# Stick-breaking attention: full-height low-half query tiles kept for the whole layer, with one fewer row-scale buffer

A Trainium2 kernel in Tile, reviewed for correctness before it was run.

## The reference

~~~python
import jax, jax.numpy as jnp
from jax import lax
import numpy as np
D_MODEL = 1024
BATCH = 1
SEQ = 1024
DEPTH = 2
MIX_WIDTH = D_MODEL
POOL_WIDTH = D_MODEL // 4
SG_WIDTH = D_MODEL // 4
SB_WIDTH = D_MODEL // 2
POOL_WINDOWS = (2, 4, 8, 16)
N_POOL_GROUPS = len(POOL_WINDOWS)
POOL_GW = POOL_WIDTH // N_POOL_GROUPS
CHUNK = 128
SG_HEADS = 4
SG_HD = SG_WIDTH // SG_HEADS
SB_HD = 64
SB_HEADS = SB_WIDTH // SB_HD
Q_BLOCK = 128
IN_COLS = POOL_WIDTH + 2 * SG_WIDTH + 3 * SB_WIDTH
D_FF = 4 * D_MODEL
EPS = 1e-6
kernel_name = "hybrid_pool_sgmlp_stickbreak_block"
def rms_norm(x, g):
    xf = x.astype(jnp.float32)
    y = xf * lax.rsqrt(jnp.mean(xf * xf, axis=-1, keepdims=True) + EPS)
    return (y * g.astype(jnp.float32)).astype(x.dtype)
def pool_mixer(h, w_grp, scale):
    B, S, _ = h.shape
    hf = h.astype(jnp.float32)
    cs = jnp.cumsum(hf, axis=1)
    t = jnp.arange(S)
    pooled = []
    for gi, w in enumerate(POOL_WINDOWS):
        c = cs[..., gi * POOL_GW:(gi + 1) * POOL_GW]
        lag = jnp.pad(c, ((0, 0), (w, 0), (0, 0)))[:, :S]
        cnt = jnp.minimum(t + 1, w).astype(jnp.float32)[None, :, None]
        pooled.append((c - lag) / cnt)
    d = (jnp.concatenate(pooled, axis=-1) - hf).astype(h.dtype)
    d = d.reshape(B, S, N_POOL_GROUPS, POOL_GW)
    y = jnp.einsum('bsgc,gcd->bsgd', d, w_grp).reshape(B, S, POOL_WIDTH)
    return y * scale
def spatial_gate(z, g_norm, w_s, b_s):
    B, S, _ = z.shape
    u, v = z[..., :SG_WIDTH], z[..., SG_WIDTH:]
    v = rms_norm(v, g_norm)
    v = v.reshape(B, S // CHUNK, CHUNK, SG_HEADS, SG_HD)
    mask = jnp.tril(jnp.ones((CHUNK, CHUNK), dtype=w_s.dtype))
    sv = jnp.einsum('hts,bnshc->bnthc', w_s * mask, v)
    sv = sv + b_s.T[None, None, :, :, None]
    return u * sv.reshape(B, S, SG_WIDTH)
def stick_breaking_attention(q, k, v):
    B, S, _ = q.shape
    nb = S // Q_BLOCK
    q = q.reshape(B, S, SB_HEADS, SB_HD).transpose(0, 2, 1, 3)
    k = k.reshape(B, S, SB_HEADS, SB_HD).transpose(0, 2, 1, 3)
    v = v.reshape(B, S, SB_HEADS, SB_HD).transpose(0, 2, 1, 3)
    qb = q.reshape(B, SB_HEADS, nb, Q_BLOCK, SB_HD).transpose(2, 0, 1, 3, 4)
    inv_sqrt_d = 1.0 / np.sqrt(SB_HD).astype(np.float32)
    tk = jnp.arange(S)
    def block(args):
        i, qi = args
        z = jnp.einsum('bhqd,bhkd->bhqk', qi, k).astype(jnp.float32) * inv_sqrt_d
        tq = i * Q_BLOCK + jnp.arange(Q_BLOCK)
        causal = (tk[None, :] < tq[:, None])[None, None]
        log_beta = jax.nn.log_sigmoid(z)
        log_1m = jnp.where(causal, jax.nn.log_sigmoid(-z), 0.0)
        after = lax.cumsum(log_1m, axis=3, reverse=True) - log_1m
        a = jnp.where(causal, jnp.exp(log_beta + after), 0.0)
        return jnp.einsum('bhqk,bhkd->bhqd', a.astype(v.dtype), v)
    out = lax.map(block, (jnp.arange(nb), qb))
    return out.transpose(1, 0, 3, 2, 4).reshape(B, S, SB_WIDTH)
def setup_inputs(seed: int = 0) -> dict:
    key = jax.random.key(seed)
    ks = jax.random.split(key, 16)
    f32 = jnp.float32
    nrm = lambda k, shape, s: jax.random.normal(k, shape, f32) * s
    return {
        "x": jax.random.normal(ks[0], (BATCH, SEQ, D_MODEL), f32),
        "norm1": 1.0 + nrm(ks[1], (DEPTH, D_MODEL), 0.02),
        "w_in": nrm(ks[2], (DEPTH, D_MODEL, IN_COLS), D_MODEL ** -0.5),
        "pool_w": nrm(ks[3], (DEPTH, N_POOL_GROUPS, POOL_GW, POOL_GW), POOL_GW ** -0.5),
        "pool_scale": 1.0 + nrm(ks[4], (DEPTH, POOL_WIDTH), 0.02),
        "sg_norm": 1.0 + nrm(ks[5], (DEPTH, SG_WIDTH), 0.02),
        "sg_w": nrm(ks[6], (DEPTH, SG_HEADS, CHUNK, CHUNK), 0.5 * CHUNK ** -0.5),
        "sg_b": 1.0 + nrm(ks[7], (DEPTH, SG_HEADS, CHUNK), 0.1),
        "w_out": nrm(ks[8], (DEPTH, MIX_WIDTH, D_MODEL), MIX_WIDTH ** -0.5),
        "norm2": 1.0 + nrm(ks[9], (DEPTH, D_MODEL), 0.02),
        "w_up": nrm(ks[10], (DEPTH, D_MODEL, D_FF), D_MODEL ** -0.5),
        "w_down": nrm(ks[11], (DEPTH, D_FF, D_MODEL), 0.5 * D_FF ** -0.5),
        "final_norm": 1.0 + nrm(ks[12], (D_MODEL,), 0.02),
    }
def reference(x, norm1, w_in, pool_w, pool_scale, sg_norm, sg_w, sg_b, w_out, norm2, w_up, w_down, final_norm):
    c1 = POOL_WIDTH
    c2 = c1 + 2 * SG_WIDTH
    c3 = c2 + SB_WIDTH
    c4 = c3 + SB_WIDTH
    for l in range(DEPTH):
        h = rms_norm(x, norm1[l])
        proj = h @ w_in[l]
        a_in, b_in = proj[..., :c1], proj[..., c1:c2]
        q, k, v = proj[..., c2:c3], proj[..., c3:c4], proj[..., c4:]
        ya = pool_mixer(a_in, pool_w[l], pool_scale[l])
        yb = spatial_gate(jax.nn.gelu(b_in), sg_norm[l], sg_w[l], sg_b[l])
        yc = stick_breaking_attention(q, k, v)
        x = x + jnp.concatenate([ya, yb, yc], axis=-1) @ w_out[l]
        h = rms_norm(x, norm2[l])
        x = x + jnp.square(jax.nn.relu(h @ w_up[l])) @ w_down[l]
    return rms_norm(x, final_norm)
_drawn_inputs = setup_inputs
def setup_inputs(seed=0):
    import zlib
    import numpy as np
    out = dict(_drawn_inputs(seed))
    spreads = {}
    factors = {'norm1': 3.154, 'pool_scale': 6.15, 'sg_norm': 8.0, 'norm2': 4.087, 'final_norm': 2.892}
    for name, (base, spread) in spreads.items():
        noise = np.random.default_rng([zlib.crc32(name.encode()), seed]).standard_normal(out[name].shape)
        drawn = base * np.exp(spread * noise) if base else spread * noise
        out[name] = __import__('jax').numpy.asarray(drawn.astype(out[name].dtype))
    for name, factor in factors.items():
        out[name] = (out[name] * factor).astype(out[name].dtype)
    return out
~~~

## The kernel before

This version passed the check below.

~~~python
from contextlib import ExitStack
import concourse.bass as bass
import concourse.tile as tile
from concourse import mybir
from concourse.masks import make_identity
F32 = mybir.dt.float32
F32R = mybir.dt.float32r
AF = mybir.ActivationFunctionType
ALU = mybir.AluOpType
PSUM = bass.MemoryType.PSUM
NOSYNC = mybir.DependencyClass.NoSync
P = 128
S = 1024
D = 1024
KT = D // P
CH = 512
NB = S // P
DEPTH = 2
NFT = 32
GRP = 4
NS = 4
NA = 8
NBIG = 4
BLK = (15, 11, 7, 3)
POOL_STEPS = 8
POOL_FROM = 22
PACED = 24
W_EARLY = 400
EVAC_EARLY = 400
TAIL = ((1, 0, 512), (0, 0, 256), (0, 256, 256))
OUT_POOL = (2, 5, 6)
EPS = 1e-6
WINDOWS = ((2, 4), (8, 16))
PADW = 16
GELU_A = 0.044715
GELU_B = 1.5957691216057308
ISQ = 0.125
C_N1 = 0
C_N2 = C_N1 + DEPTH * KT
C_NF = C_N2 + DEPTH * KT
C_PS = C_NF + KT
C_IC = C_PS + DEPTH * 2
C_END = C_IC + 2 * PADW
def trunk_kernel(tc, xT, w_in, w_out, w_up, w_down, pool_w, sgw, sgb, sgn, cst, outT):
    nc = tc.nc
    with ExitStack() as ctx:
        per = ctx.enter_context(tc.tile_pool(name="per", bufs=1))
        pps = ctx.enter_context(tc.tile_pool(name="pps", bufs=1, space=PSUM))
        ident = per.tile([P, P], F32, name="ident")
        make_identity(nc, ident)
        ones = per.tile([P, 2], F32, name="ones")
        nc.vector.memset(ones, 1.0)
        mhalf = per.tile([P, 4], F32, name="mhalf")
        nc.vector.memset(mhalf, -0.5)
        warm = per.tile([P, 2], F32, name="warm")
        nc.scalar.activation(warm, ones, AF.Sigmoid)
        cs = per.tile([P, C_END], F32, name="cs")
        nc.sync.dma_start(cs, cst)
        uid = [0]
        def nm(s):
            uid[0] += 1
            return f"{s}_{uid[0]}"
        def t512(tag, bufs, dt=F32, pool=None):
            return (pool or per).tile([P, CH], dt, tag=tag, name=nm(tag), bufs=bufs)
        def tmp():
            return t512("tmp", 4)
        def psj():
            return pps.tile([P, CH], F32, tag="pj", name=nm("pj"), bufs=2)
        misc = [None]
        def psm():
            return misc[0]()
        xh, xl, rbc, rst = {}, {}, {}, {}
        acc = {}
        def early(n):
            return tc.high_priority(offset=n)
        def split(hi, lo, src):
            nc.scalar.copy(hi, src)
            nc.vector.tensor_sub(lo, src, hi.bitcast(F32))
        def put_x(k, c, src, gain):
            g = cs[:, gain + k : gain + k + 1]
            h = t512("xh", 16, F32R)
            nc.scalar.activation(h, src, AF.Copy, scale=g)
            lo = t512("xl", 16, F32R)
            nc.vector.scalar_tensor_tensor(
                out=lo, in0=src, scalar=g, in1=h.bitcast(F32), op0=ALU.mult, op1=ALU.subtract
            )
            xh[k, c], xl[k, c] = h, lo
        def add_sq(k, c, src, two=None):
            if k == 0:
                acc[c] = []
            new = len(acc[c]) <= int(two is not None)
            if new:
                acc[c].append(t512("th", 2, F32, two) if acc[c] else t512("rbc", 3))
            a = acc[c][k % len(acc[c])]
            sq = a if new else tmp()
            if two is None or k % 2:
                nc.scalar.activation(sq, src, AF.Square)
            else:
                nc.gpsimd.tensor_mul(sq, src, src)
            if not new:
                (nc.vector if two is not None and k % 2 else nc.gpsimd).tensor_add(a, a, sq)
        def rms_col(c):
            rst[c] = inv_rms([[a[:, b * P : (b + 1) * P] for a in acc[c]] for b in range(4)])
        def inv_rms(blocks):
            ps = psm()
            n = len(blocks)
            for b, parts in enumerate(blocks):
                for i, a in enumerate(parts):
                    nc.tensor.matmul(ps[:, 2 * b : 2 * b + 2], a, ones, start=i == 0, stop=i == len(parts) - 1)
            r = per.tile([P, 4], F32, tag="rst", name=nm("rst"), bufs=4)
            nc.vector.tensor_scalar(
                out=r[:, 0:n], in0=ps[:, 0 : 2 * n].rearrange("p (b two) -> p b two", two=2)[:, :, 0],
                scalar1=1.0 / D, scalar2=EPS, op0=ALU.mult, op1=ALU.add,
            )
            nc.gpsimd.tensor_tensor(out=r[:, 0:n], in0=r[:, 0:n], in1=mhalf[:, 0:n], op=ALU.pow)
            return r
        def rms_row(c):
            rbc[c] = bcast(rst[c], 4)
        def bcast(r, n):
            pb = psm()
            for b in range(n):
                nc.tensor.matmul(pb[:, b * P : (b + 1) * P], r[:, b : b + 1].broadcast_to([P, P]), ident, start=True, stop=True)
            bc = t512("rbc", 3)
            nc.scalar.copy(bc[:, 0 : n * P], pb[:, 0 : n * P])
            return bc
        def rms(*cs_):
            for c in cs_:
                rms_col(c)
            for c in cs_:
                rms_row(c)
        def load_w(src, pool=None, tag="w", bufs=2):
            raw = per.tile([P, D], F32, tag="raw", name=nm("raw"), bufs=2)
            pool = pool or per
            h = pool.tile([P, D], F32R, tag=tag + "h", name=nm(tag + "h"), bufs=bufs)
            lo = pool.tile([P, D], F32R, tag=tag + "l", name=nm(tag + "l"), bufs=bufs)
            nc.sync.dma_start(raw, src)
            with early(W_EARLY):
                split(h, lo, raw)
            return h, lo
        pace = []
        def mm3(ps, wx, first, last):
            n = len(wx)
            for i, ((ah, al), (bh, bl)) in enumerate(wx):
                mm = nc.tensor.matmul(ps, ah, bh, start=first and i == 0, stop=False)
                if pace and first and i == 0:
                    tc.add_manual_dep(
                        mm.ins, pace.pop(), mybir.DependencyInfo(NOSYNC, mybir.DependencyReason.DATA), reason="pace"
                    )
                nc.tensor.matmul(ps, ah, bl, start=False, stop=False)
                nc.tensor.matmul(ps, al, bh, start=False, stop=last and i == n - 1)
        def proj(w, c, bank=None):
            ps = (bank or psj)()
            mm3(
                ps,
                [((w[0][:, k * P : (k + 1) * P], w[1][:, k * P : (k + 1) * P]), (xh[k, c], xl[k, c])) for k in range(KT)],
                True, True,
            )
            return ps
        def proj_tok(w2, c, o, out):
            for k in range(KT):
                xs_ = tuple(t[k, c][:, o * P : (o + 1) * P] for t in (xh, xl))
                ws_ = tuple(t[:, (k % 4) * 256 : (k % 4 + 1) * 256] for t in w2[k // 4])
                mm3(out, [(xs_, ws_)], k == 0, k == KT - 1)
        def tok_steps(w2, start, evac):
            bank = []
            def step(c, o):
                if o == 0:
                    start(c)
                if o % 2 == 0:
                    bank.append(psj())
                out = bank[-1][:, (o % 2) * 256 : (o % 2) * 256 + 256]
                proj_tok(w2, c, o, out)
                with early(EVAC_EARLY):
                    evac(c, o, out)
                if (c, o) == (0, 3):
                    prefetch()
            return [lambda c=c, o=o: step(c, o) for c in (1, 0) for o in range(4)]
        xd = ctx.enter_context(tc.tile_pool(name="xd", bufs=1, space=bass.MemoryType.DRAM))
        xres = {}
        for k in range(KT):
            for c in (1, 0):
                xres[0, k, c] = xT[k * P : (k + 1) * P, c * CH : (c + 1) * CH]
                xres[1, k, c] = xd.tile([P, CH], F32, tag=f"xd{k}{c}", name=f"xd_{k}_{c}")
        order = []
        for l in range(DEPTH):
            order += [w_in[l, i] for i in (4, 0, 12, 13, 5, 1, 6, 2, 14, 15, 7, 3, 8, 9, 16, 17, 10, 11)]
            order += [w_out[l, i] for i in (4, 5, 6, 7, 0, 1, 2, 3)]
            order += [w_up[l, i] for i in range(NFT)]
        ready = []
        def prefetch():
            if order:
                ready.append(load_w(order.pop(0)))
        def next_w(ahead=True):
            if not ready:
                prefetch()
            w = ready.pop(0)
            if ahead:
                prefetch()
            return w
        def next_two():
            return [next_w(False), next_w(False)]
        for l in range(DEPTH):
            yp = tc.tile_pool(name=f"yp{l}", bufs=1, side="right", reuse_waits="tile")
            yp_ = yp.__enter__()
            yatt, pa, xg, xu = {}, [], {}, {}
            arp = tc.tile_pool(name=f"ar{l}", bufs=1, side="right", reuse_waits="tile")
            ar = arp.__enter__()
            with (
                tc.tile_pool(name=f"at{l}", bufs=1, reuse_waits="tile") as at,
                tc.tile_pool(name=f"ap{l}", bufs=1, space=PSUM, reuse_waits="tile") as ap,
            ):
                misc[0] = lambda: ap.tile([P, CH], F32, tag="t", name=nm("t"), bufs=2)
                v2, kx, qh, ql = {}, {}, {}, {}
                HI = (slice(0, 64), slice(64, 128))
                LO = (slice(64, 128), slice(0, 64))
                def v_steps(hf):
                    w2 = []
                    def start(c):
                        if not w2:
                            w2.extend(next_two())
                        for pr in (2 * hf, 2 * hf + 1):
                            v2[pr, c] = (at if pr == 3 else ar).tile(
                                [P, 4, 2, P], F32R, tag=("v0", "v1", "v0", "v3")[pr], name=nm("v"), bufs=2
                            )
                    def evac(c, o, ps):
                        for i in range(2):
                            t = v2[2 * hf + i, c]
                            p3 = ps[:, i * P : (i + 1) * P].rearrange("p (h d) -> p h d", h=2)
                            sc = rst[c][:, o : o + 1]
                            nc.scalar.activation(t[:, o, :, 0:64], p3, AF.Copy, scale=sc)
                            nc.vector.scalar_tensor_tensor(
                                out=t[:, o, :, 64:128], in0=p3, scalar=sc,
                                in1=t[:, o, :, 0:64].bitcast(F32), op0=ALU.mult, op1=ALU.subtract,
                            )
                    return tok_steps(w2, start, evac)
                def k_evac(pr, c, ps):
                    t = tmp()
                    nc.vector.tensor_mul(t, ps, rbc[c])
                    for h in range(2):
                        kt = t512(f"kx{pr % 2}", 4, F32R, at if pr % 2 else ar)
                        nc.scalar.copy(kt[HI[h]], t[HI[h]])
                        nc.vector.tensor_sub(kt[LO[h]], t[HI[h]], kt[HI[h]].bitcast(F32))
                        kx[pr, h, c] = kt
                def q_evac(pr, c, ps):
                    t = tmp()
                    nc.vector.tensor_mul(t, ps, rbc[c])
                    qlo = t512("ql", 2, F32R, at)
                    for h in range(2):
                        qt = t512("qh", 4, F32R, at)
                        nc.scalar.copy(qt[HI[h]], t[HI[h]])
                        nc.gpsimd.tensor_scalar(
                            out=qt[LO[h]], in0=t[HI[h]], scalar1=1.0, scalar2=0.0, op0=ALU.mult, op1=ALU.add
                        )
                        nc.vector.tensor_sub(qlo[HI[h]], t[HI[h]], qt[HI[h]].bitcast(F32))
                        qh[pr, h, c] = qt
                    ql[pr, c] = qlo
                def qk_steps(pr):
                    w = []
                    def step(c, evac, new):
                        if new:
                            w.append(next_w())
                        ps = proj(w[-1], c)
                        with early(EVAC_EARLY):
                            evac(pr, c, ps)
                    return [
                        lambda c=c, evac=evac: step(c, evac, c == 1) for evac in (k_evac, q_evac) for c in (1, 0)
                    ]
                def sticks(pr, h, i):
                    c, o = divmod(i, 4)
                    qs = slice(o * P, (o + 1) * P)
                    prev, res = None, {}
                    for kc in ((0, 1) if c == 0 else (1,)):
                        lo = o * P if kc == c else 0
                        w = CH - lo
                        z = ap.tile([P, CH], F32, tag="z", name=nm("z"), bufs=3)
                        kt = kx[pr, h, kc]
                        nc.tensor.matmul(z[:, 0:w], qh[pr, h, c][:, qs], kt[:, lo:CH], start=True, stop=False)
                        mm = nc.tensor.matmul(z[:, 0:w], ql[pr, c][HI[h], qs], kt[HI[h], lo:CH], start=False, stop=True)
                        last_qk[0] = mm.ins.name
                        s = t512("s", NS, F32, at)
                        a = t512("a", NA, F32, at)
                        nc.scalar.activation(s[:, lo:CH], z[:, 0:w], AF.Sigmoid, scale=-ISQ)
                        nc.scalar.activation(a[:, lo:CH], z[:, 0:w], AF.Sigmoid, scale=ISQ)
                        if prev is None:
                            for t, fill in ((s, 1.0), (a, 0.0)):
                                nc.gpsimd.affine_select(
                                    out=t[:, lo : lo + P], in_=t[:, lo : lo + P], pattern=[[1, P]],
                                    compare_op=ALU.is_gt, fill=fill, base=0, channel_multiplier=-1,
                                )
                        else:
                            nc.gpsimd.tensor_mul(a[:, 0:1], a[:, 0:1], prev[:, CH - 1 : CH])
                        sl = s[:, lo:CH]
                        nc.vector.tensor_tensor_scan(
                            sl, sl, sl, 1.0 if prev is None else prev[:, CH - 1 : CH], ALU.mult, ALU.bypass
                        )
                        nc.gpsimd.tensor_mul(a[:, lo + 1 : CH], a[:, lo + 1 : CH], s[:, lo : CH - 1])
                        prev = s
                        res[kc] = a
                    return res
                def attend(pr, c, j, h, aw):
                    po = ap.tile([P, CH], F32, tag="av", name=nm("av"), bufs=1)
                    kbs = [2 * j + 1, 2 * j] + list(range(2 * j + 2, NB))
                    for u in range(0, len(kbs), 2):
                        pt = ap.tile([P, CH], F32, tag="t", name=nm("t"), bufs=2)
                        wd, spans = 0, []
                        for kb in kbs[u : u + 2]:
                            b0 = wd
                            for qq in range(2):
                                if kb < 2 * j + qq:
                                    continue
                                kc, ko = divmod(kb, 4)
                                nc.tensor.transpose(pt[:, wd : wd + P], aw[qq][kc][:, ko * P : (ko + 1) * P], ident)
                                wd += P
                            spans.append((kb, b0, wd))
                        th = t512("th", 2, F32R, at)
                        nc.scalar.copy(th[:, 0:wd], pt[:, 0:wd])
                        tl = t512("tl", 2, F32R, at)
                        nc.vector.tensor_sub(tl[:, 0:wd], pt[:, 0:wd], th[:, 0:wd].bitcast(F32))
                        for kb, b0, b1 in spans:
                            vv = v2[pr, kb // 4][:, kb % 4, h, :]
                            out = po[:, 0 : b1 - b0]
                            nc.tensor.matmul(out, vv, th[:, b0:b1], start=kb == kbs[0], stop=False)
                            nc.tensor.matmul(out, vv, tl[:, b0:b1], start=False, stop=kb == kbs[-1])
                    if (pr, c) not in yatt:
                        yatt[pr, c] = t512("y", 8, F32, yp_)
                    ysl = slice((j % 2) * 256, (j % 2) * 256 + 256)
                    yt = at.tile([P, 256], F32, tag="yt", name=nm("yt"), bufs=2)
                    nc.scalar.copy(yt[HI[h]], po[LO[h], 0:256])
                    nc.vector.tensor_add(yatt[pr, c][HI[h], ysl], po[HI[h], 0:256], yt[HI[h]])
                last_qk = [None]
                xs = {}
                def load_x(c, ks):
                    for k in ks:
                        xs[k, c] = t512(*(("a", NA) if len(xs) % 12 < 8 else ("s", NS)), F32, at)
                        nc.sync.dma_start(xs[k, c], xres[0, k, c])
                def use_x(c):
                    for k in range(KT):
                        put_x(k, c, xs[k, c], C_N1)
                    for k in range(KT):
                        add_sq(k, c, xs[k, c], at)
                if l == 0:
                    load_x(1, range(1))
                    prefetch()
                    load_x(1, range(1, 4))
                    prefetch()
                    load_x(1, range(4, 8))
                    use_x(1)
                    load_x(0, range(8))
                wkq = next_two()
                pkq = [ap.tile([P, CH], F32, tag="z", name=nm("z"), bufs=3) for _ in range(2)]
                for k in range(KT):
                    for w, ps in zip(wkq, pkq):
                        mm3(ps, [(tuple(t[:, k * P : (k + 1) * P] for t in w), (xh[k, 1], xl[k, 1]))], k == 0, k == KT - 1)
                if l == 0:
                    rms(1)
                    use_x(0)
                    rms(0)
                else:
                    rms(1, 0)
                k_evac(0, 1, pkq[0])
                q_evac(0, 1, pkq[1])
                units = [(pr, c, j, h) for pr in range(4) for c, j in ((1, 3), (1, 2), (0, 1), (0, 0)) for h in range(2)]
                fill = {}
                def spread(steps, lo, hi):
                    cost = [BLK[units[n][2]] for n in range(lo, hi)]
                    done, tot = 0, 0
                    for n in range(lo, hi):
                        tot += cost[n - lo]
                        upto = -(-len(steps) * tot // sum(cost))
                        fill.setdefault(n, []).extend(steps[done:upto])
                        done = upto
                vs = v_steps(0)
                def p0_step(i):
                    ps = proj(wkq[i], 0)
                    with early(EVAC_EARLY):
                        (k_evac, q_evac)[i](0, 0, ps)
                    prefetch()
                p0 = [lambda: p0_step(0), lambda: p0_step(1)]
                def pool_steps():
                    w = []
                    def step(i, c):
                        if c == 1:
                            w.append(next_w())
                            pa.append(ar.tile([P, S], F32, tag="v1", name=nm("pa"), bufs=2))
                        ps = proj(w[-1], c)
                        with early(EVAC_EARLY):
                            nc.vector.tensor_mul(pa[i][:, c * CH : (c + 1) * CH], ps, rbc[c])
                    return [lambda i=i, c=c: step(i, c) for i in range(2) for c in (1, 0)]
                def gate_v_steps():
                    w2 = []
                    def start(c):
                        if not w2:
                            w2.extend(next_two())
                        for hf in range(2):
                            xg[c, hf] = t512("kx0", 4, F32, ar)
                    def evac(c, o, ps):
                        nc.scalar.activation(
                            xg[c, o // 2][:, (o % 2) * 256 : (o % 2) * 256 + 256], ps, AF.Copy,
                            scale=rst[c][:, o : o + 1],
                        )
                    return tok_steps(w2, start, evac)
                def gate_u_steps():
                    w, t = [], []
                    def step(pr, c):
                        if c == 1:
                            w.append(next_w())
                            t.append(ar.tile([P, S], F32, tag="v0", name=nm("xu"), bufs=2))
                        xu[pr, c] = t[pr][:, c * CH : (c + 1) * CH]
                        ps = proj(w[-1], c)
                        with early(EVAC_EARLY):
                            nc.vector.tensor_mul(xu[pr, c], ps, rbc[c])
                    return [lambda pr=pr, c=c: step(pr, c) for pr in range(2) for c in (1, 0)]
                fill[0] = p0 + vs[0:4]
                fill[2] = vs[4:6]
                fill[3] = vs[6:8]
                spread(qk_steps(1), 4, 8)
                spread(qk_steps(2), 8, 16)
                vs = v_steps(1)
                fill[15] += vs[0:2]
                fill[16] = vs[2:4]
                spread(vs[4:8], 17, 20)
                spread(qk_steps(3), 19, 24)
                rest = pool_steps() + gate_v_steps() + gate_u_steps()
                spread(rest[0:POOL_STEPS], POOL_FROM, 32)
                pend = None
                for n, (pr, c, j, h) in enumerate(units):
                    aw = [sticks(pr, h, 2 * j + e) for e in range(2)]
                    if pend is not None:
                        attend(*pend)
                    for f in fill.get(n, ()):
                        if n >= PACED:
                            pace[:] = [last_qk[0]]
                        f()
                        pace.clear()
                    pend = (pr, c, j, h, aw)
                attend(*pend)
                for f in rest[POOL_STEPS:]:
                    f()
            pop = tc.tile_pool(name=f"po{l}", bufs=1, space=PSUM, reuse_waits="tile")
            pop_ = pop.__enter__()
            def pso():
                return pop_.tile([P, CH], F32, tag="po", name=nm("po"), bufs=4)
            def psg():
                return pop_.tile([P, CH], F32, tag="pg", name=nm("pg"), bufs=2)
            misc[0] = psg
            yq = tc.tile_pool(name=f"yq{l}", bufs=1, side="right", reuse_waits="tile")
            yq_ = yq.__enter__()
            yh, yl = {}, {}
            def split_y(half):
                for k in range(4):
                    for c in (1, 0):
                        if half == 1:
                            src = yatt[k, c]
                        elif k < 2:
                            src = pa[k][:, c * CH : (c + 1) * CH]
                        else:
                            src = xu[k - 2, c]
                        h, lo = t512("yh", 8, F32R, yq_), t512("yl", 8, F32R, yq_)
                        split(h, lo, src)
                        yh[4 * half + k, c], yl[4 * half + k, c] = h, lo
            def out_proj(half, evac):
                for mp in range(4):
                    w = next_w()
                    for me in range(2):
                        m = 2 * mp + me
                        for c in (1, 0):
                            ps = pso()
                            mm3(
                                ps,
                                [
                                    (
                                        tuple(t[:, (me * 4 + k) * P : (me * 4 + k + 1) * P] for t in w),
                                        (yh[4 * half + k, c], yl[4 * half + k, c]),
                                    )
                                    for k in range(4)
                                ],
                                True, True,
                            )
                            evac(m, c, ps)
            x1 = {}
            def first(m, c, ps):
                xr = tmp()
                nc.sync.dma_start(xr, xres[l, m, c])
                x1[m, c] = t512("xh", 16)
                nc.vector.tensor_add(x1[m, c], ps, xr)
            with tc.tile_pool(name=f"mx{l}", bufs=1, reuse_waits="tile") as mx:
                def big(dt=F32):
                    return mx.tile([P, S], dt, tag="big", name=nm("big"), bufs=NBIG)
                pw = tmp()[:, 0:256].rearrange("p (i d) -> p i d", i=2)
                nc.gpsimd.memset(pw, 0.0)
                for g in range(4):
                    r = slice((g % 2) * 64, (g % 2) * 64 + 64)
                    nc.sync.dma_start(pw[r, g // 2, r], pool_w[l, g])
                pwh = mx.tile([P, 2, P], F32R, name="pwh")
                nc.scalar.copy(pwh, pw)
                pwl = mx.tile([P, 2, P], F32R, name="pwl")
                nc.vector.tensor_sub(pwl, pw, pwh.bitcast(F32))
                for i in range(2):
                    a = pa[i]
                    cur, wdw = a, 1
                    sums = {}
                    while wdw < WINDOWS[i][1]:
                        rows = slice(64, 128) if 2 * wdw == WINDOWS[i][1] else slice(0, 128)
                        nx = big()
                        ln = S - wdw
                        nc.gpsimd.tensor_add(nx[rows, 0:ln], cur[rows, 0:ln], cur[rows, wdw:S])
                        nc.vector.tensor_copy(nx[rows, ln:S], cur[rows, ln:S])
                        cur = nx
                        wdw *= 2
                        sums[wdw] = cur
                    E0 = S - PADW
                    for e in range(2):
                        rows = slice(64 * e, 64 * e + 64)
                        win = WINDOWS[i][e]
                        sm = sums[win]
                        ic = cs[rows, C_IC + i * PADW : C_IC + (i + 1) * PADW]
                        nc.vector.tensor_mul(sm[rows, E0:S], sm[rows, E0:S], ic)
                        nc.vector.tensor_sub(a[rows, E0:S], sm[rows, E0:S], a[rows, E0:S])
                        nc.vector.scalar_tensor_tensor(
                            out=a[rows, 0:E0], in0=sm[rows, 0:E0], scalar=1.0 / win, in1=a[rows, 0:E0],
                            op0=ALU.mult, op1=ALU.subtract,
                        )
                    dh = big(F32R)
                    nc.scalar.copy(dh, a)
                    dl = big(F32R)
                    nc.vector.tensor_sub(dl, a, dh.bitcast(F32))
                    psc = cs[:, C_PS + 2 * l + i : C_PS + 2 * l + i + 1]
                    for c in (1, 0):
                        csl = slice(c * CH, (c + 1) * CH)
                        ps = psg()
                        mm3(ps, [((pwh[:, i, :], pwl[:, i, :]), (dh[:, csl], dl[:, csl]))], True, True)
                        nc.scalar.activation(a[:, csl], ps, AF.Copy, scale=psc)
                sw = tmp().rearrange("p (h t) -> p h t", h=4)
                nc.sync.dma_start(sw, sgw[l])
                nc.gpsimd.affine_select(
                    out=sw, in_=sw, pattern=[[0, 4], [-1, P]], compare_op=ALU.is_ge, fill=0.0,
                    base=0, channel_multiplier=1,
                )
                swh = mx.tile([P, 4, P], F32R, name="swh")
                nc.scalar.copy(swh, sw)
                swl = mx.tile([P, 4, P], F32R, name="swl")
                nc.vector.tensor_sub(swl, sw, swh.bitcast(F32))
                sb = mx.tile([P, 2, P], F32, name="sb")
                nc.sync.dma_start(sb, sgb[l])
                gn = mx.tile([P, 256], F32, name="gn")
                nc.sync.dma_start(gn, sgn[l].partition_broadcast(P))
                def gelu(dst, src, t):
                    nc.gpsimd.tensor_mul(t, src, src)
                    nc.gpsimd.tensor_scalar(out=t, in0=t, scalar1=GELU_A, scalar2=1.0, op0=ALU.mult, op1=ALU.add)
                    nc.gpsimd.tensor_mul(t, t, src)
                    nc.scalar.activation(t, t, AF.Sigmoid, scale=GELU_B)
                    nc.vector.tensor_mul(dst, src, t)
                for c in (1, 0):
                    t = big()
                    ss = mx.tile([P, 4], F32, tag="ss", name=nm("ss"), bufs=2)
                    for hf in range(2):
                        x = xg[c, hf]
                        th = t[:, hf * CH : (hf + 1) * CH]
                        gelu(x, x, th)
                        for o in range(2):
                            sl = slice(o * 256, (o + 1) * 256)
                            nc.scalar.activation(
                                th[:, sl], x[:, sl], AF.Square, accum_out=ss[:, 2 * hf + o : 2 * hf + o + 1]
                            )
                    nc.vector.tensor_scalar(out=ss, in0=ss, scalar1=1.0 / 256, scalar2=EPS, op0=ALU.mult, op1=ALU.add)
                    nc.gpsimd.tensor_tensor(out=ss, in0=ss, in1=mhalf, op=ALU.pow)
                    vh, vl = big(F32R), big(F32R)
                    for hf in range(2):
                        x = xg[c, hf]
                        for o in range(2):
                            sl = slice(o * 256, (o + 1) * 256)
                            nc.vector.scalar_tensor_tensor(
                                out=x[:, sl], in0=x[:, sl], scalar=ss[:, 2 * hf + o : 2 * hf + o + 1], in1=gn,
                                op0=ALU.mult, op1=ALU.mult,
                            )
                        split(vh[:, hf * CH : (hf + 1) * CH], vl[:, hf * CH : (hf + 1) * CH], x)
                    for pr in range(2):
                        u = xu[pr, c]
                        gelu(u, u, t512("gt", 3, F32, mx))
                        g = t512("gt", 3, F32, mx)
                        for b2 in range(2):
                            ps = psg()
                            for e in range(2):
                                o = 2 * b2 + e
                                vs = slice(o * 256 + pr * P, o * 256 + pr * P + P)
                                rhs = tuple(
                                    w_[:, 2 * pr : 2 * pr + 2, :].rearrange("p h t -> p (h t)") for w_ in (swh, swl)
                                )
                                mm3(ps[:, 256 * e : 256 * e + 256], [((vh[:, vs], vl[:, vs]), rhs)], True, True)
                            p4 = ps.rearrange("p (b h t) -> p b h t", b=2, h=2)
                            for h in range(2):
                                rows = slice(64 * h, 64 * h + 64)
                                nc.vector.tensor_add(
                                    g[rows, 256 * b2 : 256 * b2 + 256].rearrange("p (b t) -> p b t", b=2),
                                    p4[rows, :, h, :],
                                    sb[rows, pr, :].unsqueeze(1).broadcast_to([64, 2, P]),
                                )
                        nc.gpsimd.tensor_mul(u, u, g)
                split_y(1)
                out_proj(1, first)
            xap = tc.tile_pool(name=f"xa{l}", bufs=1, reuse_waits="tile")
            xap_ = xap.__enter__()
            xa = {}
            def second(m, c, ps):
                xa[m, c] = t512("xa", 16, F32, xap_)
                nc.vector.tensor_add(xa[m, c], ps, x1[m, c])
                put_x(m, c, xa[m, c], C_N2 + l * KT)
                add_sq(m, c, xa[m, c])
            split_y(0)
            out_proj(0, second)
            yq.__exit__(None, None, None)
            arp.__exit__(None, None, None)
            yp.__exit__(None, None, None)
            misc[0] = psg
            def finish(c, t, n, parts):
                nb = n // P
                bc = bcast(inv_rms([[a[:, b * P : (b + 1) * P] for a in parts] for b in range(nb)]), nb)[:, 0:n]
                per_dma = CH // n
                for k0 in range(0, KT, per_dma):
                    o = t512("xh", 16)
                    for e in range(per_dma):
                        k = k0 + e
                        x = xa[k, c][:, t : t + n]
                        oe = o[:, e * n : (e + 1) * n]
                        g = cs[:, C_NF + k : C_NF + k + 1]
                        if k % 8 in OUT_POOL:
                            nc.gpsimd.tensor_scalar(out=oe, in0=x, scalar1=g, scalar2=0.0, op0=ALU.mult, op1=ALU.add)
                            nc.gpsimd.tensor_mul(oe, oe, bc)
                        else:
                            nc.vector.scalar_tensor_tensor(out=oe, in0=x, scalar=g, in1=bc, op0=ALU.mult, op1=ALU.mult)
                    dst = outT[k0 * P : (k0 + per_dma) * P, c * CH + t : c * CH + t + n]
                    (nc.sync, nc.scalar)[k0 // per_dma % 2].dma_start(
                        dst.rearrange("(k p) t -> p k t", p=P), o.rearrange("p (k t) -> p k t", k=per_dma)
                    )
            with tc.tile_pool(name=f"ml{l}", bufs=1, reuse_waits="tile") as ml:
                rms(1, 0)
                for g in range(NFT // GRP):
                    last = g == NFT // GRP - 1
                    ah, al = {}, {}
                    for f in range(GRP):
                        w = next_w()
                        for c in (1, 0):
                            ps = proj(w, c, pso if (g, f) == (0, 1) else None)
                            r = tmp()
                            nc.vector.scalar_tensor_tensor(
                                out=r, in0=ps, scalar=0.0, in1=rbc[c], op0=ALU.max, op1=ALU.mult
                            )
                            h = t512("ah", 8, F32R, ml)
                            nc.scalar.activation(h, r, AF.Square)
                            nc.gpsimd.tensor_mul(r, r, r)
                            lo = t512("al", 8, F32R, ml)
                            nc.vector.tensor_sub(lo, r, h.bitcast(F32))
                            ah[f, c], al[f, c] = h, lo
                    wd = [load_w(w_down[l, g * GRP + f], ml, "d", 4) for f in range(GRP)]
                    if last and l == DEPTH - 1:
                        mcs = [(m, c, t, n) for c, t, n in TAIL for m in range(KT)]
                    else:
                        mcs = [(m, c, 0, CH) for m in range(KT) for c in (1, 0)]
                    for m, c, t, n in mcs:
                        ps = pso()[:, 0:n]
                        msl = slice(m * P, (m + 1) * P)
                        ts = slice(t, t + n)
                        mm3(
                            ps,
                            [((wd[f][0][:, msl], wd[f][1][:, msl]), (ah[f, c][:, ts], al[f, c][:, ts])) for f in range(GRP)],
                            True, True,
                        )
                        x = xa[m, c][:, ts]
                        nc.vector.tensor_add(x, ps, x)
                        if last and l < DEPTH - 1:
                            put_x(m, c, x, C_N1 + (l + 1) * KT)
                            nc.sync.dma_start(xres[l + 1, m, c], x)
                            add_sq(m, c, x)
                        elif last:
                            sq = t512("xl", 16, F32)[:, 0:n]
                            nc.scalar.activation(sq, x, AF.Square)
                            if m == 0:
                                sums = sq
                            elif m < KT - 1:
                                nc.gpsimd.tensor_add(sums, sums, sq)
                            else:
                                finish(c, t, n, (sums, sq))
            xap.__exit__(None, None, None)
            pop.__exit__(None, None, None)
def _layout(i):
    import numpy as np
    f = lambda a: np.ascontiguousarray(a)
    x = i["x"]
    w_in = i["w_in"]
    L = w_in.shape[0]
    def mtiles(w):
        r, c = w.shape[1:]
        return w.reshape(L, r // P, P, c // P, P).transpose(0, 3, 2, 1, 4).reshape(L, c // P, P, r)
    def vtiles(w):
        c = w.shape[2]
        return w.reshape(L, 2, 4, P, c // 256, 256).transpose(0, 4, 1, 3, 2, 5).reshape(L, c // 128, P, 1024)
    out = {}
    out["xT"] = f(x[0, ::-1].T)
    out["w_in"] = f(np.concatenate([
        mtiles(w_in[:, :, 768:1280]),
        mtiles(w_in[:, :, 1280:1792]),
        mtiles(w_in[:, :, 0:256]),
        mtiles(w_in[:, :, 256:512]),
        vtiles(w_in[:, :, 1792:2304]),
        vtiles(w_in[:, :, 512:768]),
    ], axis=1))
    wo = i["w_out"].reshape(L, 2, 4, P, 4, 2, P)
    out["w_out"] = f(wo.transpose(0, 1, 4, 3, 5, 2, 6).reshape(L, 8, P, 1024))
    out["w_up"] = f(mtiles(i["w_up"]))
    out["w_down"] = f(i["w_down"].reshape(L, NFT, P, D))
    out["pool_w"] = f(i["pool_w"])
    out["sgw"] = f(i["sg_w"][:, :, ::-1, ::-1].transpose(0, 3, 1, 2))
    sgb = i["sg_b"][:, :, ::-1].reshape(L, 2, 2, 1, P)
    out["sgb"] = f(np.broadcast_to(sgb, (L, 2, 2, 64, P)).transpose(0, 2, 3, 1, 4).reshape(L, P, 2, P))
    out["sgn"] = f(i["sg_norm"])
    col = lambda a: a.reshape(-1, P).T
    ic = np.empty((P, 2, PADW), np.float32)
    t = np.arange(PADW)[::-1] + 1
    for a in range(2):
        for e in range(2):
            ic[64 * e : 64 * e + 64, a] = 1.0 / np.minimum(t, WINDOWS[a][e])
    out["cst"] = f(np.concatenate([
        col(i["norm1"]), col(i["norm2"]), col(i["final_norm"]), col(i["pool_scale"]), ic.reshape(P, -1),
    ], axis=1))
    return out
def kernel(**inputs):
    import numpy as np
    import concourse.bacc as bacc
    from concourse.bass_utils import run_bass_kernel_spmd
    arrs = _layout({k: np.asarray(v) for k, v in inputs.items()})
    nc = bacc.Bacc("TRN2", target_bir_lowering=False, num_devices=1)
    arrays, args = {}, []
    for name, a in arrs.items():
        arrays[f"in_{name}"] = a
        args.append(nc.dram_tensor(f"in_{name}", a.shape, mybir.dt.from_np(a.dtype), kind="ExternalInput").ap())
    args.append(nc.dram_tensor("out_T", (D, S), F32, kind="ExternalOutput").ap())
    with tile.TileContext(nc, schedule_with_timeline_sim=True) as tc:
        trunk_kernel(tc, *args)
    r = run_bass_kernel_spmd(nc, [arrays], core_ids=[0])
    return r.results[0]["out_T"].T[::-1][None].copy()
~~~

## The change

The low-order query residue moves from a rotating two-slot tag to four tiles per layer, one per head and sequence half. Their unused 64 partitions are zeroed once, so the second QK matmul can contract over all 128 partitions of `kx` with the same tile shape as the first. The zero rows cancel the low-key half, so the product is still residue times high key. The `rbc` tag drops from three slots to two to pay for part of the extra SBUF.

~~~diff
--- before.py
+++ after.py
@@ -89,9 +89,9 @@
             if k == 0:
                 acc[c] = []
             new = len(acc[c]) <= int(two is not None)
             if new:
-                acc[c].append(t512("th", 2, F32, two) if acc[c] else t512("rbc", 3))
+                acc[c].append(t512("th", 2, F32, two) if acc[c] else t512("rbc", 2))
             a = acc[c][k % len(acc[c])]
             sq = a if new else tmp()
             if two is None or k % 2:
                 nc.scalar.activation(sq, src, AF.Square)
@@ -119,9 +119,9 @@
         def bcast(r, n):
             pb = psm()
             for b in range(n):
                 nc.tensor.matmul(pb[:, b * P : (b + 1) * P], r[:, b : b + 1].broadcast_to([P, P]), ident, start=True, stop=True)
-            bc = t512("rbc", 3)
+            bc = t512("rbc", 2)
             nc.scalar.copy(bc[:, 0 : n * P], pb[:, 0 : n * P])
             return bc
         def rms(*cs_):
             for c in cs_:
@@ -212,8 +212,12 @@
                 misc[0] = lambda: ap.tile([P, CH], F32, tag="t", name=nm("t"), bufs=2)
                 v2, kx, qh, ql = {}, {}, {}, {}
                 HI = (slice(0, 64), slice(64, 128))
                 LO = (slice(64, 128), slice(0, 64))
+                for h in range(2):
+                    for c in (1, 0):
+                        ql[h, c] = at.tile([P, CH], F32R, name=nm("ql"))
+                        nc.gpsimd.memset(ql[h, c][LO[h]].bitcast(F32), 0.0)
                 def v_steps(hf):
                     w2 = []
                     def start(c):
                         if not w2:
@@ -243,18 +247,16 @@
                         kx[pr, h, c] = kt
                 def q_evac(pr, c, ps):
                     t = tmp()
                     nc.vector.tensor_mul(t, ps, rbc[c])
-                    qlo = t512("ql", 2, F32R, at)
                     for h in range(2):
                         qt = t512("qh", 4, F32R, at)
                         nc.scalar.copy(qt[HI[h]], t[HI[h]])
                         nc.gpsimd.tensor_scalar(
                             out=qt[LO[h]], in0=t[HI[h]], scalar1=1.0, scalar2=0.0, op0=ALU.mult, op1=ALU.add
                         )
-                        nc.vector.tensor_sub(qlo[HI[h]], t[HI[h]], qt[HI[h]].bitcast(F32))
+                        nc.vector.tensor_sub(ql[h, c][HI[h]], t[HI[h]], qt[HI[h]].bitcast(F32))
                         qh[pr, h, c] = qt
-                    ql[pr, c] = qlo
                 def qk_steps(pr):
                     w = []
                     def step(c, evac, new):
                         if new:
@@ -274,9 +276,9 @@
                         w = CH - lo
                         z = ap.tile([P, CH], F32, tag="z", name=nm("z"), bufs=3)
                         kt = kx[pr, h, kc]
                         nc.tensor.matmul(z[:, 0:w], qh[pr, h, c][:, qs], kt[:, lo:CH], start=True, stop=False)
-                        mm = nc.tensor.matmul(z[:, 0:w], ql[pr, c][HI[h], qs], kt[HI[h], lo:CH], start=False, stop=True)
+                        mm = nc.tensor.matmul(z[:, 0:w], ql[h, c][:, qs], kt[:, lo:CH], start=False, stop=True)
                         last_qk[0] = mm.ins.name
                         s = t512("s", NS, F32, at)
                         a = t512("a", NA, F32, at)
                         nc.scalar.activation(s[:, lo:CH], z[:, 0:w], AF.Sigmoid, scale=-ISQ)
~~~

## The check

The check is the build for the chip, then a run in the instruction-level simulator with its race detector on. The run must end, and the outputs must be finite and agree with the reference within bounds. The ways it can end:

A. it passes
B. a data race: two accesses to the same memory (SBUF, PSUM or DRAM) that nothing orders, a PSUM bank conflict among them
C. a semaphore race: a wait that different increments can meet, or an increment or clear that is not ordered with a wait and can change what the wait sees
D. deadlock or hang: instructions wait on each other for ever, whether the build finds the cycle, the simulator stops, or the run times out
E. NaN or inf turns up in an output or on the way
F. wrong values: finite, but they differ from the reference by more than the check allows
G. a read of memory that was never written or still holds another tile's data, or an access out of bounds
H. the build refuses the kernel: no space, an operand or instruction that the hardware rules do not allow, or a check of the builder such as low-precision accumulation
I. the chip stops the program with an error

## The review, before the run

**Arithmetic of the new matmul: safe.** `kt[HI[h]]` holds high k and `kt[LO[h]]` holds low k. With `ql[h, c][LO[h]]` zero, `ql[h, c][:, qs]` against `kt[:, lo:CH]` gives q_lo·k_hi, as before. The memset covers `LO[h]` and every `q_evac` covers `HI[h]`, so no byte is read unwritten.

**`rbc` with two slots: safe.**
- Layer 0 start: the order is acc[1], row[1], acc[0], row[0]. acc[0] takes acc[1]'s slot after the `inv_rms` matmuls, and row[0] takes acc[0]'s.
- `second`: acc[1] and acc[0] replace the two attention rows, whose last readers come earlier. `rms(1, 0)` computes both columns before either row, so both slots free in time.
- Last MLP group: the accumulators follow the final `rbc[c]` read at f=3.
- `finish`: the third broadcast waits only for the first one's readers.

**SBUF space: tight but fits.** `per` is about 101 KiB, `yp` 16, `ar` 24 and `at` 66 (v3 8, kx1 8, qh 8, ql 8, s 8, a 16, th 4, tl 4, yt 2). That is about 207 KiB. The Trainium skill's page "SBUF — State Buffer" gives about 208 KiB usable.

**Reuse of `ql` across head pairs: least trusted.** Before, each `q_evac(pr, c)` took a new tile. Its slot came free only after every reader of the old tile, including readers traced later. Now pairs share `ql[h, c]`, so program order alone decides which value a reader sees. Every `sticks` of pair pr on half c must therefore be traced before `q_evac(pr+1, c)`.

Within unit n the order is `sticks`, `attend`, then `fill[n]`. The steps are k c1, k c0, q c1, q c0.
- `spread(qk_steps(1), 4, 8)`: costs 11, 11, 15, 15 put one step in each unit. q c0 lands in fill[7], after the last c=0 unit. Safe.
- `spread(qk_steps(3), 19, 24)`: costs 7, 11, 11, 15, 15 (sum 59) put q c1 at 22 and q c0 at 23. Safe.
- `spread(qk_steps(2), 8, 16)`: costs 3, 3, 7, 7, 11, 11, 15, 15 (sum 72). At n=13, ceil(4·42/72)=3, so q c1 runs there. At n=14, ceil(4·57/72)=4, so q c0 runs there.

So `q_evac(2, 0)` is traced after unit 14 and before unit 15, which is (pr=1, c=0, j=0, h=1). Unit 15 still needs pair 1's `ql[1, 0]`. Its second matmuls now have a read-after-write dependency on pair 2's `tensor_sub(ql[h, c][HI[h]], ...)`.

**The resulting cycle.** That `tensor_sub` reads `qt`, a fresh tile of `t512("qh", 4, F32R, at)`.
- The four `qh` slots are held by pair 2's (h0, c1), (h1, c1) and (h0, c0), plus pair 1's (h1, c0). The new (h1, c0) tile needs that last one.
- Its remaining readers are unit 15's first matmuls. There are two values of e and `kc` in (0, 1), so four matmuls with four `z` tiles.
- `z` has `bufs=3`. The fourth first-matmul needs an earlier `z` released, which needs its sigmoids, which need its second matmul.
- That second matmul waits for `ql[1, 0]`, then `qt`, then the `qh` slot, then the fourth first-matmul.

No reordering on PE breaks this, because four `z` tiles cannot share three slots before any second matmul runs. The old code had no such edge, since unit 15 read the old `ql` tile. The builder should report the slot deadlock while scheduling. If the slots had allowed progress, unit 15 would have used pair 2's residue with pair 1's high query, giving wrong values.

**Remaining doubts.** The memset through `.bitcast(F32)` into an F32R matmul operand could meet a builder rule, and the thin SBUF margin could be refused. Both are less likely. Semaphores come from Tile, so B and C are remote.

Chances: A 0.03, B 0.01, C 0.01, D 0.83, E 0.01, F 0.05, G 0.01, H 0.04, I 0.01.

Forecast: D

## The result

The version deadlocked.

~~~text
DeadlockException: Deadlock detected!
Tile z_429_2012 (needed by I-2013, InstMatmult from kernel.py::279) is waiting for a slot of tag 'z' of pool 'ap0' (bufs=3); all of that tag's slots are held by z_420_1976, z_423_1989, z_426_1999.
Tile qh_419_1972 (needed by I-1973, InstTensorCopy from kernel.py::253) is waiting for a slot of tag 'qh' of pool 'at0' (bufs=4); all of that tag's slots are held by qh_273_1351, qh_391_1845, qh_392_1849, qh_418_1968.
Tile kx1_546_2683 (needed by I-2684, InstTensorCopy from kernel.py::245) is waiting for a slot of tag 'kx1' of pool 'at0' (bufs=4); all of that tag's slots are held by kx1_185_965, kx1_213_1087, kx1_522_2575, kx1_523_2578.
Tile pa_605_2913 (needed by I-2939, InstTensorTensor from kernel.py::389) is waiting for a slot of tag 'v1' of pool 'ar0' (bufs=2); all of that tag's slots are held by v_112_477, v_139_678.
Tile pj_634_3067 (needed by I-3068, InstMatmult from kernel.py::144) is waiting for a slot of tag 'pj' of pool 'pps' (bufs=2); all of that tag's slots are held by pj_606_2914, pj_607_2940.
Tile wh_639_3103 (needed by I-3106, InstTensorCopy from kernel.py::77) is waiting for a slot of tag 'wh' of pool 'per' (bufs=2); all of that tag's slots are held by wh_518_2543, wh_603_2908.
Tile raw_819_4004 (needed by I-4007, InstDMACopy from kernel.py::136) is waiting for a slot of tag 'raw' of pool 'per' (bufs=2); all of that tag's slots are held by raw_638_3102, raw_721_3457.
If the tiles on a line above must be live at the same time, raise bufs= for their tag or give some of them another tag.
  line 739, in kernel: with tile.TileContext(nc, schedule_with_timeline_sim=True) as tc:
~~~

## The repair

A later version passed the same check. Against the failing version:

~~~diff
--- before.py
+++ after.py
@@ -90,7 +90,7 @@
                 acc[c] = []
             new = len(acc[c]) <= int(two is not None)
             if new:
-                acc[c].append(t512("th", 2, F32, two) if acc[c] else t512("rbc", 2))
+                acc[c].append(t512("rbc", 2) if two is None else t512("th" if acc[c] else "tl", 2, F32, two))
             a = acc[c][k % len(acc[c])]
             sq = a if new else tmp()
             if two is None or k % 2:
@@ -213,10 +213,6 @@
                 v2, kx, qh, ql = {}, {}, {}, {}
                 HI = (slice(0, 64), slice(64, 128))
                 LO = (slice(64, 128), slice(0, 64))
-                for h in range(2):
-                    for c in (1, 0):
-                        ql[h, c] = at.tile([P, CH], F32R, name=nm("ql"))
-                        nc.gpsimd.memset(ql[h, c][LO[h]].bitcast(F32), 0.0)
                 def v_steps(hf):
                     w2 = []
                     def start(c):
@@ -254,8 +250,10 @@
                         nc.gpsimd.tensor_scalar(
                             out=qt[LO[h]], in0=t[HI[h]], scalar1=1.0, scalar2=0.0, op0=ALU.mult, op1=ALU.add
                         )
-                        nc.vector.tensor_sub(ql[h, c][HI[h]], t[HI[h]], qt[HI[h]].bitcast(F32))
-                        qh[pr, h, c] = qt
+                        qlo = t512(f"ql{h}", 2, F32R, at)
+                        nc.gpsimd.memset(qlo[LO[h]].bitcast(F32), 0.0)
+                        nc.vector.tensor_sub(qlo[HI[h]], t[HI[h]], qt[HI[h]].bitcast(F32))
+                        qh[pr, h, c], ql[pr, h, c] = qt, qlo
                 def qk_steps(pr):
                     w = []
                     def step(c, evac, new):
@@ -277,7 +275,7 @@
                         z = ap.tile([P, CH], F32, tag="z", name=nm("z"), bufs=3)
                         kt = kx[pr, h, kc]
                         nc.tensor.matmul(z[:, 0:w], qh[pr, h, c][:, qs], kt[:, lo:CH], start=True, stop=False)
-                        mm = nc.tensor.matmul(z[:, 0:w], ql[h, c][:, qs], kt[:, lo:CH], start=False, stop=True)
+                        mm = nc.tensor.matmul(z[:, 0:w], ql[pr, h, c][:, qs], kt[:, lo:CH], start=False, stop=True)
                         last_qk[0] = mm.ins.name
                         s = t512("s", NS, F32, at)
                         a = t512("a", NA, F32, at)
~~~

## Which parts matter

Each of these was run through the same check:

- only the part of the repair at lines 93 to 93 (from `acc[c].append(t512("th", 2, F32, two) if acc[c] else t512("rbc", 2))`) of the failing version: deadlocked, as before
- only the part of the repair at lines 257 to 258 (from `nc.vector.tensor_sub(ql[h, c][HI[h]], t[HI[h]], qt[HI[h]].bitcast(F32)`) of the failing version: was refused by the build ("ValueError: Not enough space for pool "at0" with 74 kb per partition, max_allocated=0 in MemoryType.SB. There was 66.8125 kb per partition left /   Pool allocated at kernel.py:209 /   line 742, in kernel: trunk_kernel(tc, *args)")
- the repair without its part at lines 93 to 93 (from `acc[c].append(t512("th", 2, F32, two) if acc[c] else t512("rbc", 2))`) of the failing version: passed the check
- the repair without its part at lines 216 to 219 (from `for h in range(2):`) of the failing version: was refused by the build ("ValueError: Not enough space for pool "at0" with 74 kb per partition, max_allocated=0 in MemoryType.SB. There was 66.8125 kb per partition left /   Pool allocated at kernel.py:209 /   line 742, in kernel: trunk_kernel(tc, *args)")

## Why

**Fault.** The change gives every head pair the same four low-residue tiles. `q_evac` writes `nc.vector.tensor_sub(ql[h, c][HI[h]], t[HI[h]], qt[HI[h]].bitcast(F32))`, and `sticks` reads `ql[h, c][:, qs]`. With no pair index, a reader sees the last write traced before it. One unit's reads are traced on the wrong side of a write.

**Code order.** `qk_steps(2)` is spread over units 8 to 15, whose costs are 3, 3, 7, 7, 11, 11, 15, 15 (sum 72). The step for q on half 1 falls in `fill[13]`, since ceil(168/72) = 3. The step for q on half 0 falls in `fill[14]`, since ceil(228/72) = 4. Unit 15 is (pr=1, c=0, j=0, h=1) and comes after it. Its second matmuls still need pair 1's `ql[1, 0]`, but the last write traced before them is pair 2's.

**The names agree.** The `nm` counter can be followed from one step to the next.
- The half-1 step in `fill[13]` ends with qh_391 and qh_392.
- Unit 14's `sticks` takes 12 names (393 to 404) and `attend` takes 11 (405 to 415). The step in `fill[14]` then takes 416 to 419, ending with qh_418 (h=0) and qh_419 (h=1).
- Unit 15 follows. Each trip of `kc` takes one `z`, one `s` and one `a`, so its four score tiles are z_420, z_423, z_426 and z_429.
- Counting back through units 8 to 13 makes qh_273 pair 1's h=1, c=0 tile.

**The cycle, in code order.**
1. qh_419, pair 2's new tile, comes first. Its `nc.scalar.copy(qt[HI[h]], t[HI[h]])` needs a slot. qh_391, qh_392 and qh_418 belong to pair 2, whose matmuls start at unit 16, so they stay held. So it waits for qh_273, whose remaining readers are unit 15's four first matmuls.
2. The `tensor_sub` that follows reads qh_419 and writes `ql[1, 0]`, so it waits too.
3. Unit 15 comes later. The second matmuls into z_420, z_423 and z_426 wait for that write. Their sigmoids, and so the release of the three `z` slots, wait for them.
4. z_429 comes last. The fourth first matmul needs one of those slots, and qh_273 is not free until it has run.

The first two tile lines of the message are these two waits. The remaining lines concern tiles with later numbers. They look like work queued behind the cycle, but they are not counted out here.

**What removes it.** The repair makes a tile per pair: `qlo = t512(f"ql{h}", 2, F32R, at)`, stored as `ql[pr, h, c]` and read as `ql[pr, h, c][:, qs]`. Unit 15 again reads pair 1's own tile, so it no longer depends on a pair-2 write. The wait reverses: pair 2's new tile waits for unit 15. This is a cure, because the reader also gets the right residue. The memset moves along because each new tile needs its `LO` rows written.

Deleting the four fixed tiles is needed for space. Keeping them beside the new tags, with or without the other parts, is refused: 74 kb wanted, 66.8125 left. The matmul line was not tested alone. By the code it must change, since the two-part key no longer exists.

Line 93 has nothing to do with it. Alone it deadlocks as before, and the repair without it passes. So `rbc` with two slots was sound.

**Raising `bufs=`.** The message's hint would not have cured this. `z`, `t`, `av` and `pj` already take 3+2+1+2 = 8 PSUM banks. A fifth `qh` slot would take `at0` from 66 (74 less the 8 of new tiles) to 68, above the 66.8125 left. If either had fitted, unit 15 would multiply pair 2's residue with pair 1's keys (not run). Whether that error would exceed the check's bound is not settled.

## On a chip

The builder stops before there is a program, so this version cannot reach a chip. The underlying mix-up is not only a checker's objection. By the code, with enough slots to get past the cycle, unit 15 would use the wrong pair's query residue on a chip too (not run).

## The review in hindsight

The forecast was right, and so was the mechanism. The deciding step was to ask of each shared tile whether every reader is traced before the next write, and to answer it with the `spread` arithmetic for all three pair changes. Two came out safe. For `spread(qk_steps(2), 8, 16)` the review found that `q_evac(2, 0)` "is traced after unit 14 and before unit 15".

It then went beyond "wrong values" by counting slots: four `qh` slots with one held for unit 15, and four `z` tiles against `bufs=3`. That settled D over F. The tile numbers in the message match this count exactly.

Where the runs test them, its other conclusions also held. `rbc` with two slots is safe, since the repair without line 93 passed. Its figure of about 66 KiB for `at` agrees with 74 kb less the 8 of the added tiles. No real flaw shows.

## What to carry to other kernels

When a rotating tile becomes a fixed one shared across trips, check for each key that its last reader of the old value is traced before the next write. Work out where a spread or pipelined schedule actually puts that write. If a reader comes after it, that reader gets the wrong value however many slots there are. Count the slots around it too: the new dependency can close a cycle with a full tag, as `qh` and `z` did here. Before raising `bufs=` as the message suggests, ask whether the waiting reader should depend on that write at all.
